# A change to a kernel

A Trainium2 kernel in Tile. Each change is traced through the code before it is run; then its result is given, and at the end why.

## The inputs

From the reference program:

~~~python
D_MODEL = 1024
BATCH = 1
SEQ = 512
DEPTH = 1
GRID_W = 64
CTX_LEN = 256
D_MIX = 2 * D_MODEL
SSD_WIDTH = D_MIX // 2
SSD_HEAD_DIM = 64
SSD_HEADS = SSD_WIDTH // SSD_HEAD_DIM
SSD_GROUPS = 2
SSD_HPG = SSD_HEADS // SSD_GROUPS
SSD_STATE = 128
SSD_CONV_CH = SSD_WIDTH + 2 * SSD_GROUPS * SSD_STATE
GDN_WIDTH = D_MIX - SSD_WIDTH
GDN_HEAD_DIM = 128
GDN_HEADS = GDN_WIDTH // GDN_HEAD_DIM
GDN_CONV_CH = 3 * GDN_WIDTH
N_DIR = 2
CONV_K = 5
CHUNK = 64
D_IN_PROJ = SSD_WIDTH + SSD_CONV_CH + N_DIR * SSD_HEADS + GDN_CONV_CH + GDN_WIDTH + 2 * N_DIR * GDN_HEADS
D_FF = ((8 * D_MODEL // 3 + 255) // 256) * 256
DEEPNORM_ALPHA = (2.0 * DEPTH) ** 0.25
DEEPNORM_BETA = (8.0 * DEPTH) ** -0.25
DT_MIN = 1e-3
DT_MAX = 1e-1
LN_EPS = 1e-5
RMS_EPS = 1e-6
kernel_name = "hymba_ssd_gdn_deepnorm_prefix_dit"
f32 = jnp.float32
_drawn_inputs = setup_inputs
def setup_inputs(seed: int = 0) -> dict:
    key = jax.random.key(seed)
    ks = iter(jax.random.split(key, 32))
    def nrm(shape, scale):
        return jax.random.normal(next(ks), shape, f32) * scale
    def dt_bias(shape):
        u = jax.random.uniform(next(ks), shape, f32)
        dt = jnp.exp(u * (math.log(DT_MAX) - math.log(DT_MIN)) + math.log(DT_MIN))
        return dt + jnp.log(-jnp.expm1(-dt))
    def a_log(shape):
        return jnp.log(jax.random.uniform(next(ks), shape, f32, 1.0, 16.0))
    L = DEPTH
    return {
        "x": nrm((BATCH, SEQ, D_MODEL), 1.0),
        "c": nrm((BATCH, D_MODEL), 1.0),
        "ctx": nrm((BATCH, CTX_LEN, D_MODEL), 1.0),
        "c_ctx": nrm((D_MODEL,), 1.0),
        "w_ada": nrm((L, D_MODEL, 6 * D_MODEL), D_MODEL ** -0.5),
        "b_ada": nrm((L, 6 * D_MODEL), 0.02),
        "w_in": nrm((L, D_MODEL, D_IN_PROJ), D_MODEL ** -0.5),
        "conv_w_ssd": nrm((L, CONV_K, SSD_CONV_CH), CONV_K ** -0.5),
        "conv_b_ssd": nrm((L, SSD_CONV_CH), 0.02),
        "dt_bias_ssd": dt_bias((L, N_DIR, SSD_HEADS)),
        "a_log_ssd": a_log((L, N_DIR, SSD_HEADS)),
        "d_skip_ssd": 1.0 + nrm((L, SSD_HEADS), 0.1),
        "norm_w_ssd": 1.0 + nrm((L, SSD_WIDTH), 0.1),
        "conv_w_gdn": nrm((L, CONV_K, GDN_CONV_CH), CONV_K ** -0.5),
        "dt_bias_gdn": dt_bias((L, N_DIR, GDN_HEADS)),
        "a_log_gdn": a_log((L, N_DIR, GDN_HEADS)),
        "norm_w_gdn": 1.0 + nrm((L, GDN_HEAD_DIM), 0.1),
        "w_out": nrm((L, D_MIX, D_MODEL), D_MIX ** -0.5 * DEEPNORM_BETA),
        "ln1_g": 1.0 + nrm((L, D_MODEL), 0.1),
        "ln1_b": nrm((L, D_MODEL), 0.02),
        "w_ffn_gate": nrm((L, D_MODEL, D_FF), D_MODEL ** -0.5),
        "w_ffn_up": nrm((L, D_MODEL, D_FF), D_MODEL ** -0.5),
        "w_ffn_down": nrm((L, D_FF, D_MODEL), D_FF ** -0.5 * DEEPNORM_BETA),
        "ln2_g": 1.0 + nrm((L, D_MODEL), 0.1),
        "ln2_b": nrm((L, D_MODEL), 0.02),
    }
def setup_inputs(seed=0):
    import zlib
    import numpy as np
    out = dict(_drawn_inputs(seed))
    spreads = {}
    factors = {'ctx': 3.531,
     'c_ctx': 2.747,
     'b_ada': 2.777,
     'conv_b_ssd': 8.0,
     'd_skip_ssd': 7.254,
     'norm_w_ssd': 2.721,
     'a_log_gdn': 12.173,
     'norm_w_gdn': 3.036,
     'ln1_b': 2.758,
     'ln2_b': 2.858}
    for name, (base, spread) in spreads.items():
        noise = np.random.default_rng([zlib.crc32(name.encode()), seed]).standard_normal(out[name].shape)
        drawn = base * np.exp(spread * noise) if base else spread * noise
        out[name] = __import__('jax').numpy.asarray(drawn.astype(out[name].dtype))
    for name, factor in factors.items():
        out[name] = (out[name] * factor).astype(out[name].dtype)
    return out
~~~

## The kernel

This version passes the check below. Parts that the changes do not touch are left out, as marked.

~~~python
import math
from contextlib import ExitStack
from itertools import chain
import concourse.bass as bass
import concourse.tile as tile
from concourse import mybir
from concourse._compat import with_exitstack
F32 = mybir.dt.float32
F32R = mybir.dt.float32r
AF = mybir.ActivationFunctionType
ALU = mybir.AluOpType
AX = mybir.AxisListType
D = 1024
SEQ = 512
CTX = 256
TOK = SEQ + CTX
KD = D // 128
DFF = 2816
KF = DFF // 128
# ... lines 20 to 33 left out
    ln1_g, ln1_b, w_ffn_gate, w_ffn_up, w_ffn_down, ln2_g, ln2_b, out, dump=None, stop=99,
):
    nc = tc.nc
    V, S, G, T = nc.vector, nc.scalar, nc.gpsimd, nc.tensor
    if dump is None:
        def dump(name, ap):
            pass
    const = ctx.enter_context(tc.tile_pool(name="const", bufs=1))
    wp = ctx.enter_context(tc.tile_pool(name="wp", bufs=2))
    dram = ctx.enter_context(tc.tile_pool(name="dram", bufs=1, space=bass.MemoryType.DRAM))
    mmps = ctx.enter_context(ExitStack())
    psm = mmps.enter_context(tc.tile_pool(name="psm", bufs=3, space=bass.MemoryType.PSUM))
    psa = mmps.enter_context(tc.tile_pool(name="psa", bufs=1, space=bass.MemoryType.PSUM))
    pst_ = mmps.enter_context(tc.tile_pool(name="pst_", bufs=1, space=bass.MemoryType.PSUM))
    psc = mmps.enter_context(tc.tile_pool(name="psc", bufs=1, space=bass.MemoryType.PSUM))
    def pa(shape, name):
        return psa.tile(shape, F32, tag="pa", name=name)
    def ptp(shape, name):
        return pst_.tile(shape, F32, tag="tp", name=name)
    def pch(shape, name, tag):
        return psc.tile(shape, F32, tag=tag, name=name)
    ident = const.tile([128, 128], F32, name="ident")
    G.memset(ident, 0.0)
    G.affine_select(out=ident, in_=ident, compare_op=ALU.not_equal, fill=1.0, base=0,
                    pattern=[[-1, 128]], channel_multiplier=1)
# ... lines 59 to 61 left out
        G.affine_select(out=t, in_=t, compare_op=ALU.is_ge, fill=fill, base=0,
                        pattern=[[1 if upper else -1, n]], channel_multiplier=-1 if upper else 1)
# ... lines 64 to 70 left out
    V.tensor_copy(out=grd64[0:64, 0, :], in_=grd_f[0:64, 0:64])
    V.tensor_copy(out=grd64[64:128, 0, :], in_=grd_b[64:128, 64:128])
    V.tensor_copy(out=grd64[0:64, 1, :], in_=grd_b[0:64, 0:64])
    V.tensor_copy(out=grd64[64:128, 1, :], in_=grd_f[64:128, 64:128])
    V.tensor_copy(out=grdA[0:64, :], in_=grd_f[0:64, 0:64])
    V.tensor_copy(out=grdA[64:128, :], in_=grd_f[64:128, 64:128])
    below = const.tile([128, 128], mybir.dt.uint8, name="below")
    V.tensor_scalar(out=below, in0=grd_f, scalar1=0.0, scalar2=None, op0=ALU.is_lt)
    mhalf = const.tile([128, 64], F32, name="mhalf")
    G.memset(mhalf, -0.5)
    mixer = ctx.enter_context(ExitStack())
    hstack = ctx.enter_context(ExitStack())
# ... lines 83 to 90 left out
    nw_ssd = vecs[:, 120:128]
    cw_gdn = vecs[:, 128:248].rearrange("p (s m) -> p s m", s=5)
    nw_gdn = vecs[:, 248:249]
    ln1c = vecs[:, 256:272].rearrange("p (a m) -> p a m", a=2)
    with tc.tile_pool(name="setup", bufs=1) as sp:
# ... lines 96 to 104 left out
        for t in range(6):
            src = x[0, t * 128:(t + 1) * 128, :] if t < 4 else ctxt[0, (t - 4) * 128:(t - 3) * 128, :]
# ... lines 107 to 120 left out
        V.tensor_copy(out=vecs[:, 0:249], in_=pv[:, 0:249])
        V.tensor_copy(out=vecs[:, 256:272], in_=pv[:, 256:272])
        xT = sp.tile([128, KD, TOK], F32, name="xT")
        for k in range(KD):
            pt = psm.tile([128, 512], F32, tag="mm", name="pt")
            pt2 = psm.tile([128, 256], F32, tag="mm", name="pt2")
            for t in range(6):
                dst = pt[:, t * 128:(t + 1) * 128] if t < 4 else pt2[:, (t - 4) * 128:(t - 3) * 128]
# ... lines 129 to 133 left out
        S.activation(out=s16, in_=c16, func=AF.Silu)
        pc = pa([128, 16], "pc")
        T.transpose(pc, s16, ident[0:16, 0:16])
        V.tensor_copy(out=sil, in_=pc)
        silc = const.tile([128, 8], F32, name="silc")
        V.tensor_copy(out=silc, in_=sil[:, 0:8])
# ... lines 140 to 151 left out
        V.tensor_tensor(out=mod.rearrange("p (g m) i -> p g m i", g=4),
                        in0=pmod.rearrange("p m (g r) -> p g m r", g=4)[:, :, :, 0:2],
                        in1=bada[:, 0:16].rearrange("p (g m) -> p g m", g=4).unsqueeze(3).to_broadcast([128, 4, 4, 2]),
                        op=ALU.add)
        V.tensor_scalar(out=mod[:, 8:16, :], in0=mod[:, 8:16, :], scalar1=1.0, scalar2=None, op0=ALU.add)
# ... lines 157 to 165 left out
    def load(src, kt=KD, n=128):
        w = wp.tile([128, kt, n], F32, tag="raw", bufs=3, name="raw")
        nc.sync.dma_start(out=w, in_=src)
        return w
    def split(raw, lo_eng):
        kt = raw.shape[1]
        n = raw.shape[2]
        hi = wp.tile([128, kt, n], F32R, tag="hi", bufs=2, name="hi")
        lo = wp.tile([128, kt, n], F32R, tag="lo", bufs=2, name="lo")
        S.copy(out=hi, in_=raw)
        lo_eng.tensor_tensor(out=lo, in0=raw, in1=hi.bitcast(F32), op=ALU.subtract)
        return hi, lo
    def mm3(ps, hi, lo, a_hi, a_lo, kt, first=True, last=True):
# ... lines 179 to 184 left out
    h_lat = ([hhi[:, k, 0:SEQ] for k in range(KD)], [hlo[:, k, 0:SEQ] for k in range(KD)])
    h_ctx = ([hhi[:, k, SEQ:TOK] for k in range(KD)], [hlo[:, k, SEQ:TOK] for k in range(KD)])
    def proj(raw, with_ctx, lo_eng=G):
        hi, lo = split(raw, lo_eng)
        pl = psm.tile([128, SEQ], F32, tag="mm", name="pl")
        mm3(pl, hi, lo, *h_lat, KD)
        pcx = None
        if with_ctx:
            pcx = psm.tile([128, CTX], F32, tag="mm", name="pcx")
# ... lines 194 to 201 stand in the diff
        s = src[:, 0:SEQ].rearrange("p (c t) -> p c t", t=64)
        op(d[:, 0:8:2, :], s[:, 0:4, :])
        for cc in range(4, 8):
            op(d[:, 2 * (7 - cc) + 1, :], s[:, cc, :])
        if with_ctx:
            d = dst[:, SEQ:TOK].rearrange("p (c t) -> p c t", t=64)
            s = src[:, SEQ:TOK].rearrange("p (c t) -> p c t", t=64)
# ... lines 209 to 228 left out
        S.activation(out=out, in_=in_, func=AF.Silu)
    def to_tok(srcT, nt, evac):
        for t0 in range(0, nt, 4):
            n = min(4, nt - t0)
            pt = ptp([128, n, 128], "ptok")
# ... lines 234 to 268 stand in the diff
        xtok, btok, bT, cT = r["xtok"], r["btok"], r["bT"], r["cT"]
# ... lines 270 to 283 stand in the diff
        V.tensor_tensor(out=cf, in0=cf, in1=bcv[:, 96 + 8 * g:104 + 8 * g].unsqueeze(1).to_broadcast([128, 4, 8]), op=ALU.add)
        yacc = r["yacc"] = sd.tile([128, 4, 512], F32, tag="yacc", name="yacc")
        for t in range(4):
            G.tensor_tensor(out=yacc[:, t, :].rearrange("p (h c) -> p h c", h=8), in0=x4[:, t], in1=b3(cf[:, t, :], 64), op=ALU.mult)
        cur = [None, None]
        orders = ([4, 5, 0, 1, 2, 3], [5, 4, 3, 2, 1, 0])
        for i in range(6):
# ... lines 291 to 297 stand in the diff
                                    in1=b3(eacs[:, d, t, hs], 64), op=ALU.mult)
                    G.tensor_tensor(out=yacc[:, t, :], in0=yacc[:, t, :], in1=yo, op=ALU.add)
                if i == 5:
                    continue
# ... lines 302 to 308 stand in the diff
                    S.copy(out=new, in_=pst)
                else:
                    V.tensor_tensor(out=new.rearrange("p (h c) -> p h c", h=8),
                                    in0=cur[d].rearrange("p (h c) -> p h c", h=8),
                                    in1=b3(decs[:, d, t, hs], 64), op=ALU.mult)
                    V.tensor_tensor(out=new, in0=new, in1=pst, op=ALU.add)
                cur[d] = new
            yield
    def ssd_intra(g, r):
        cbt, yacc = r["cbt"], r["yacc"]
        x4 = r["xtok"].rearrange("p t (h c) -> p t h c", h=8)
        hs = slice(8 * g, 8 * g + 8)
        msk = below.unsqueeze(1).to_broadcast([128, 8, 128])
        for t in range(4):
            rows_ = []
            for d in range(2):
                rb = sd.tile([128, 8, 128], F32, tag=f"rb{d}", bufs=2, name="rb")
                nc.sync.dma_start(out=rb.rearrange("p h l -> p (h l)"),
                                  in_=a_d[d, t, hs, :].rearrange("h l -> (h l)").unsqueeze(0).to_broadcast([128, 1024]))
                rows_.append(rb)
            rf, rb = rows_
            for j in range(8):
                S.activation(out=rf[:, j, :], in_=rf[:, j, :], func=AF.Identity, bias=nacs[:, t, 8 * g + j:8 * g + j + 1])
            G.tensor_tensor(out=rb, in0=rb, in1=b3(acs[:, 1, t, hs], 128), op=ALU.subtract)
            V.copy_predicated(rf, msk, rb)
            S.activation(out=rf, in_=rf, func=AF.Exp)
            V.tensor_tensor(out=rf, in0=rf, in1=cbt[:, t, :].unsqueeze(1).to_broadcast([128, 8, 128]), op=ALU.mult)
            G.tensor_tensor(out=rb, in0=rf, in1=b3(dtc[:, t, 16 + 8 * g:24 + 8 * g], 128), op=ALU.mult)
# ... lines 337 to 349 stand in the diff
            S.activation(out=zt[:, t, :], in_=yacc[:, t, :], func=AF.Square, accum_out=ss[:, t:t + 1])
        V.tensor_scalar(out=ss, in0=ss, scalar1=1.0 / 512, scalar2=RMS_EPS, op0=ALU.mult, op1=ALU.add)
        G.tensor_tensor(out=ss, in0=ss, in1=mhalf[:, 0:4], op=ALU.pow)
# ... lines 353 to 365 stand in the diff
    def perm_silu(acc, dlat, dctx):
        a = acc[:, 0:SEQ].rearrange("p (c t) -> p c t", t=64)
        silu(dlat[:, :, 0, :], a[:, 0:4, :])
        for cc in range(4, 8):
            silu(dlat[:, 7 - cc, 1, :], a[:, cc, :])
        if dctx is not None:
            a = acc[:, SEQ:TOK].rearrange("p (c t) -> p c t", t=64)
# ... lines 373 to 387 left out
    def gdn_proj(hg):
        for i in range(2):
            h = 2 * hg + i
            for nm, m in (("k", 8 + h), ("v", 16 + h), ("q", h)):
                pl, pcx = proj(load(win(QKV0 + 128 * m, 128)), nm != "q")
                acc = conv(pl, pcx, cw_gdn[:, :, m], None)
                src = cv.tile([128, 6, 128], F32, tag="chT", name="src")
                perm_silu(acc, halves(src[:, 0:4, :]), None if nm == "q" else halves(src[:, 4:6, :]))
                if nm == "q":
                    nc.scalar.dma_start(out=qT_d[h], in_=src[:, 0:4, :])
                    def ev(pt):
                        for j in range(4):
                            jk = cv.tile([128, 128], F32, tag="junk", bufs=1, name="jk")
                            S.activation(out=jk, in_=pt[:, j, :], func=AF.Square, accum_out=ssq[:, h, j:j + 1])
                    pairs_to_tok(src, 4, ev)
                else:
                    dst = cv.tile([128, 6, 128], F32, tag="dst", name="dst")
                    pairs_to_tok(src[:, 0:4, :], 4, lambda pt: S.copy(out=dst[:, 0:4, :], in_=pt))
                    pairs_to_tok(src[:, 4:6, :], 2, lambda pt: S.copy(out=dst[:, 4:6, :], in_=pt))
                    if nm == "k":
                        nc.scalar.dma_start(out=kT_d[h], in_=src)
                        for j in range(6):
                            jk = cv.tile([128, 128], F32, tag="junk", bufs=1, name="jk")
                            S.activation(out=jk, in_=dst[:, j, :], func=AF.Square, accum_out=ssk[:, h, j:j + 1])
                    nc.scalar.dma_start(out=(kt_d if nm == "k" else vt_d)[h], in_=dst)
                yield
    def gdn_load(hg):
        r = {"k": gp.tile([128, 2, 6, 128], F32, tag="kl", bufs=2, name="kl"),
             "q": gp.tile([128, 2, 4, 128], F32, tag="ql", bufs=2, name="ql")}
        nc.sync.dma_start(out=r["k"], in_=kT_d[2 * hg:2 * hg + 2].rearrange("h p j t -> p h j t"))
        nc.sync.dma_start(out=r["q"], in_=qT_d[2 * hg:2 * hg + 2].rearrange("h p j t -> p h j t"))
        return r
    def gdn_prep(hg, r):
# ... lines 421 to 424 left out
        V.tensor_scalar(out=sk, in0=sk, scalar1=RMS_EPS, scalar2=None, op0=ALU.add)
        G.tensor_tensor(out=r2, in0=sk, in1=mhalf[:, 0:12].rearrange("p (a b) -> p a b", a=2), op=ALU.pow)
        rb2 = r2.unsqueeze(2).to_broadcast([128, 2, 2, 6])
        beta = lb[:, 1, hs]
        c1 = gd.tile([128, 2, 2, 6], F32, tag="c1", bufs=2, name="c1")
# ... lines 430 to 432 left out
        V.tensor_tensor(out=c1, in0=rb2, in1=beta, op=ALU.mult)
        V.tensor_tensor(out=ee, in0=c1, in1=rb2, op=ALU.mult)
# ... lines 435 to 442 left out
        S.copy(out=er, in_=pe)
# ... lines 444 to 446 left out
        at = gd.tile([128, 32, 64], F32, tag="at", name="at")
# ... lines 448 to 452 left out
        V.tensor_tensor(out=a24, in0=a24, in1=b3(gsc[:, n0:n0 + 24], 64), op=ALU.subtract)
        V.tensor_tensor(out=a24, in0=a24, in1=grdA.unsqueeze(1).to_broadcast([128, 24, 64]), op=ALU.min)
# ... lines 455 to 464 left out
        S.activation(out=a24, in_=a24, func=AF.Exp)
        S.activation(out=qk, in_=qk, func=AF.Exp)
# ... lines 467 to 500 left out
        V.transpose(out=us.rearrange("p a b -> p b a"), in_=at[:, :, 0:32].rearrange("p n b -> p b n"))
# ... lines 502 to 512 left out
        V.transpose(out=rx.rearrange("p n b -> p b n"), in_=rr.rearrange("p a b -> p b a"))
        V.transpose(out=ry.rearrange("p n a -> p a n"), in_=rr)
# ... lines 515 to 517 left out
        for b0 in (0, 12):
            py = pa([128, 12, 32], "py1")
# ... lines 520 to 535 left out
            for ty in range(2):
                a, b = b0 + 6 * ty, b0 + 6 * ty + 6
                for hf in range(2):
                    s0, s1 = slice(64 * hf, 64 * hf + 32), slice(64 * hf + 32, 64 * hf + 64)
                    src = rx if ty == hf else ry
# ... lines 541 to 546 left out
        V.tensor_tensor(out=tt, in0=tt, in1=b3(c1.rearrange(fl), 64), op=ALU.mult)
        r["tt"] = tt.rearrange("p (h y j) t -> p h y j t", h=2, y=2)
        return r
    def gdn_chain(hg, r):
        n0 = 24 * hg
        hs = slice(2 * hg, 2 * hg + 2)
        oacc = gd.tile([128, 4, 2, 128], F32, tag="oacc", name="oacc")
# ... lines 554 to 556 left out
        lo, up = slice(0, 64), slice(64, 128)
        for si, (ty, j) in enumerate(STEPS):
# ... lines 559 to 590 left out
            for i in range(2):
                if not last:
                    if i == 0:
                        pDs = psc.tile([128, 2, 2, 128], F32, tag="pD", name="pD")
                    pD = pDs[:, i]
# ... lines 596 to 614 left out
            if lat and ty == Q_:
                G.tensor_tensor(out=oacc[:, j], in0=oacc[:, j], in1=oq, op=ALU.add)
        return oacc
    def gate_proj(h):
        pl, _ = proj(load(win(GATE0 + 128 * h, 128)), False)
        gT = cv.tile([128, 4, 128], F32, tag="chT", name="gT")
        perm_silu(pl, halves(gT), None)
        pt = ptp([128, 4, 128], "pgt")
        for j in range(4):
            T.transpose(pt[:, j, :], gT[:, j, :], ident)
# ... lines 625 to 631 stand in the diff
            for j in range(4):
                S.activation(out=jk, in_=oacc[:, j, i, :], func=AF.Square, accum_out=f[:, i, j:j + 1])
        fs = gd.tile([128, 2, 4], F32, tag="fs", name="fs")
        hs = slice(2 * hg, 2 * hg + 2)
        V.tensor_scalar(out=fs, in0=ssq[:, hs, :], scalar1=RMS_EPS, scalar2=128.0 * RMS_EPS, op0=ALU.add, op1=ALU.mult)
        V.scalar_tensor_tensor(out=f, in0=f, scalar=1.0 / 128, in1=fs, op0=ALU.mult, op1=ALU.add)
        G.tensor_tensor(out=f, in0=f, in1=mhalf[:, 0:8].rearrange("p (a b) -> p a b", a=2), op=ALU.pow)
        for i in range(2):
# ... lines 640 to 656 stand in the diff
            dump(f"yT{8 + h}", yT)
    def run(*gens):
        for g_ in gens:
            for _ in g_:
                pass
    def weave(*parts):
        live = [[0.5 / n, n, g_] for g_, n in parts]
        while live:
            e = min(live, key=lambda x_: x_[0])
            try:
                next(e[2])
# ... lines 668 to 675 stand in the diff
    cum_b = tri("cum_b", 1.0, 0.0, 128, False, sm)
    cumP = sm.tile([128, 128], F32, name="cumP")
    cumQ = sm.tile([128, 128], F32, name="cumQ")
    one_l = sm.tile([128, 128], F32, name="one_l")
    one_u = sm.tile([128, 128], F32, name="one_u")
    for t_ in (cumP, cumQ, one_l, one_u):
        G.memset(t_, 0.0)
    G.memset(one_l[0:64, :], 1.0)
    G.memset(one_u[64:128, :], 1.0)
    V.tensor_copy(out=cumP[0:64, 0:64], in_=cum_f[0:64, 0:64])
    V.tensor_copy(out=cumP[64:128, 64:128], in_=cum_b[64:128, 64:128])
    V.tensor_copy(out=cumQ[0:64, 0:64], in_=cum_b[0:64, 0:64])
    V.tensor_copy(out=cumQ[64:128, 64:128], in_=cum_f[64:128, 64:128])
    raws = wp.tile([128, KD, 128], F32, tag="raw", bufs=3, name="raws")
# ... lines 690 to 693 left out
    R = cv.tile([128, TOK], F32, tag="chT", name="R")[0:64]
    S.copy(out=R[:, 0:SEQ], in_=ps_l[0:64, :])
    V.tensor_copy(out=R[:, SEQ:TOK], in_=ps_c[0:64, :])
# ... lines 697 to 706 left out
    S.activation(out=aex, in_=bcv[:, 48:96], func=AF.Exp)
    V.tensor_scalar(out=aex, in0=aex, scalar1=-1.0, scalar2=None, op0=ALU.mult)
    Rp = cv.tile([128, TOK], F32, tag="chT", name="Rp")[0:64]
# ... lines 710 to 715 left out
    NS = 48
    xs_ = sm.tile([128, 6, NS], F32, tag="xs_", name="xs_")
    V.tensor_tensor(out=xs_[:, :, 0:32], in0=pn[:, :, 0:32],
                    in1=bcv[:, 0:32].unsqueeze(1).to_broadcast([128, 6, 32]), op=ALU.add)
    V.tensor_tensor(out=xs_[:, :, 32:48], in0=pp[:, :, 48:64],
                    in1=bcv[:, 32:48].unsqueeze(1).to_broadcast([128, 6, 16]), op=ALU.add)
# ... lines 722 to 725 left out
    V.tensor_scalar(out=e_, in0=xs_, scalar1=-1.0, scalar2=None, op0=ALU.mult)
    V.tensor_tensor(out=e_, in0=e_, in1=xs_, op=ALU.min)
    S.activation(out=e_, in_=e_, func=AF.Exp)
    V.tensor_scalar(out=z_, in0=e_, scalar1=2.0, scalar2=None, op0=ALU.add)
    V.reciprocal(out=z_, in_=z_)
    V.tensor_tensor(out=z_, in0=z_, in1=e_, op=ALU.mult)
    V.tensor_tensor(out=q_, in0=z_, in1=z_, op=ALU.mult)
    V.tensor_scalar(out=p_, in0=q_, scalar1=1.0 / 17.0, scalar2=None, op0=ALU.mult)
    for n in (15, 13, 11, 9, 7, 5, 3):
# ... lines 735 to 741 stand in the diff
    gl = sm.tile([128, 6, 2, 16], F32, tag="gl", name="gl")
    V.tensor_tensor(out=gl[:, :, 0, :], in0=spl[:, :, 32:48],
                    in1=aex[:, 32:48].unsqueeze(1).to_broadcast([128, 6, 16]), op=ALU.mult)
    S.activation(out=gl[:, :, 1, :], in_=pp[:, :, 32:48], func=AF.Exp, scale=-1.0)
    V.tensor_scalar(out=gl[:, :, 1, :], in0=gl[:, :, 1, :], scalar1=1.0, scalar2=None, op0=ALU.add)
    V.reciprocal(out=gl[:, :, 1, :], in_=gl[:, :, 1, :])
    lb = const.tile([128, 2, 8, 2, 6], F32, name="lb")
# ... lines 749 to 764 left out
    V.tensor_copy(out=gcol, in_=pg[:, 0, :])
    S.activation(out=decl, in_=pg[:, 1:3, :], func=AF.Exp)
    V.tensor_tensor(out=wend[0:64], in0=pg[0:64, 1, :], in1=gcol[0:64], op=ALU.subtract)
    V.tensor_tensor(out=wend[64:128], in0=pg[64:128, 2, :], in1=gcol[64:128], op=ALU.subtract)
# ... lines 769 to 793 left out
                    op=ALU.mult)
    pacs = pa([128, 2, 192], "pacs")
# ... lines 796 to 808 stand in the diff
    V.tensor_tensor(out=wdt.rearrange(f2), in0=pacs[:, 1, :], in1=acs.rearrange(f2), op=ALU.subtract)
    V.tensor_scalar(out=wdt, in0=wdt, scalar1=0.0, scalar2=None, op0=ALU.min)
    S.activation(out=wdt.rearrange(f2), in_=wdt.rearrange(f2), func=AF.Exp)
    V.tensor_tensor(out=wdt.rearrange("p d t h -> p t d h"), in0=wdt.rearrange("p d t h -> p t d h"),
                    in1=dtc.rearrange("p t (d h) -> p t d h", d=2), op=ALU.mult)
    dump("acs", acs)
    a_d = dram.tile([2, 4, 16, 128], F32, name="a_d")
    for d in range(2):
        par = pa([64, 128], "par")
        T.transpose(par, acs[:, d, 0:4, :].rearrange("p t h -> p (t h)"), ident)
        arw = sm.tile([64, 128], F32, tag="arw", bufs=2, name="arw")
# ... lines 820 to 873 stand in the diff
            w = pool.tile([128, D], F32, tag="wa2", bufs=2, name="wa2")
            nc.sync.dma_start(out=w, in_=w_ada[0, k * 128:(k + 1) * 128, seg * D:(seg + 1) * D])
            if k == 0:
                V.tensor_scalar(out=acc, in0=w, scalar1=silc[:, 0:1], scalar2=None, op0=ALU.mult)
            else:
                V.scalar_tensor_tensor(out=acc, in0=w, scalar=silc[:, k:k + 1], in1=acc, op0=ALU.mult, op1=ALU.add)
        if isinstance(row, int):
            pb = pst([128, 8], "pb8")
            for m in range(8):
                T.matmul(pb[:, m:m + 1], acc[:, m * 128:(m + 1) * 128], ones[:, 0:1], start=True, stop=True)
            V.tensor_tensor(out=mod2[:, row], in0=pb, in1=bada[:, 8 * seg:8 * seg + 8], op=ALU.add)
        else:
            for n in range(2):
# ... lines 887 to 894 stand in the diff
        hi = pool.tile([128, 2, 512], F32R, tag="hi", bufs=nb, name="whi")
        lo = pool.tile([128, 2, 512], F32R, tag="lo", bufs=nb, name="wlo")
        V.tensor_tensor(out=raw, in0=raw, in1=gate[:, n0:n0 + 512].unsqueeze(1).to_broadcast([128, 2, 512]), op=ALU.mult)
        split_to(raw, hi, lo, G)
        return hi, lo
    def split_to(raw, hi, lo, eng):
        S.copy(out=hi, in_=raw)
        eng.tensor_tensor(out=lo, in0=raw, in1=hi.bitcast(F32), op=ALU.subtract)
    def load_act(pool, kk):
        raw = wp.tile([128, SEQ], F32, tag="raw", bufs=3, name="yraw")
        nc.sync.dma_start(out=raw, in_=yT_d[kk])
        hi = pool.tile([128, SEQ], F32R, tag="yhi", bufs=2, name="yhi")
        lo = pool.tile([128, SEQ], F32R, tag="ylo", bufs=2, name="ylo")
        split_to(raw, hi, lo, G)
        return hi, lo
    def mmt(ps, ahi, alo, whi, wlo, first, last):
        T.matmul(ps, ahi, whi, start=first, stop=False)
        T.matmul(ps, ahi, wlo, start=False, stop=False)
        T.matmul(ps, alo, whi, start=False, stop=last)
    def tok(t):
        return slice(t * 128, (t + 1) * 128)
    def add_x1(ps, t, n):
        xs = x1[:, t, n * 512:(n + 1) * 512]
# ... lines 918 to 924 stand in the diff
                    yhi, ylo = load_act(fp, kk + q)
                    for t in range(4):
                        mmt(pss[t], yhi[:, tok(t)], ylo[:, tok(t)], whi[:, q], wlo[:, q], kk + q == k0, kk + q == k1 - 1)
            for t in range(4):
                add_x1(pss[t], t, n)
    def stats(t, n, st):
        V.bn_stats(out=st[:, n, :], in_=x1[:, t, n * 512:(n + 1) * 512])
    def rstd(st):
        mv = post.tile([128, 2], F32, tag="bmv", bufs=2, name="bmv")
        V.bn_aggr(out=mv, in_=st.rearrange("p a b -> p (a b)"))
        rs = post.tile([128, 1], F32, tag="brs", bufs=2, name="brs")
        V.tensor_scalar(out=rs, in0=mv[:, 1:2], scalar1=LN_EPS, scalar2=None, op0=ALU.add)
        G.tensor_tensor(out=rs, in0=rs, in1=mhalf[:, 0:1], op=ALU.pow)
        return mv[:, 0:1], rs
    def stat_tile():
# ... lines 940 to 980 stand in the diff
        stats(t, 0, st[t])
    for t in range(4):
        pw = psm.tile([128, 512], F32, tag="mm", name="pw")
        for kk in range(4):
            whi, wlo = wres[kk // 2]
            mmt(pw, om[kk][0][:, tok(t)], om[kk][1][:, tok(t)], whi[:, kk % 2], wlo[:, kk % 2], kk == 0, kk == 3)
        add_x1(pw, t, 1)
# ... lines 988 to 992 left out
        for k4 in range(2):
# ... lines 994 to 998 left out
            for q in range(4):
                k = 4 * k4 + q
                V.tensor_scalar(out=hb[:, q, :], in0=ph[:, q, :], scalar1=mod2[:, 0, k:k + 1], scalar2=mod2[:, 1, k:k + 1],
                                op0=ALU.mult, op1=ALU.add)
            S.copy(out=h2hi[:, 4 * k4:4 * k4 + 4, tok(t)], in_=hb)
            G.tensor_tensor(out=h2lo[:, 4 * k4:4 * k4 + 4, tok(t)], in0=hb, in1=h2hi[:, 4 * k4:4 * k4 + 4, tok(t)].bitcast(F32),
                            op=ALU.subtract)
    f2s.close()
# ... lines 1007 to 1014 stand in the diff
        return split(load(wsrc[0].rearrange("(k p) c -> p k c", p=128)[:, :, m * 128:(m + 1) * 128]), G)
    def ffn_mm(ps, hl, a, b):
        mm3(ps[:, a:b], *hl, [h2hi[:, k, a:b] for k in range(KD)], [h2lo[:, k, a:b] for k in range(KD)], KD)
    for m in range(KF):
        pgu = [psm.tile([128, SEQ], F32, tag="mm", name="pf") for _ in range(2)]
# ... lines 1020 to 1023 left out
        sg = fq.tile([128, SEQ], F32, tag="sg", bufs=2, name="sg")
        silu(sg, pgu[0])
        V.tensor_tensor(out=sg, in0=sg, in1=pgu[1], op=ALU.mult)
        S.copy(out=guhi[:, m, :], in_=sg)
        V.tensor_tensor(out=gulo[:, m, :], in0=sg, in1=guhi[:, m, :].bitcast(F32), op=ALU.subtract)
# ... lines 1029 to 1035 stand in the diff
            for t in range(4):
                V.tensor_tensor(out=x1[:, t, :], in0=x1[:, t, :], in1=lnr[0], op=ALU.mult)
                V.tensor_tensor(out=x1[:, t, :], in0=x1[:, t, :], in1=lnr[1], op=ALU.add)
# ... lines 1039 to 1045 stand in the diff
        held = []
        for kk in range(0, KF, 2):
            keep = n == 1 and kk >= KF - RES
            whi, wlo = slab(w_ffn_down[0], kk, n * 512, g2, rp if keep else wp, RES // 2 if keep else 2)
            if keep:
                held.append((kk, whi, wlo))
                continue
# ... lines 1053 to 1071 left out
def kernel(**inputs):
# ... lines 1073 to 1079 left out
    for name in _INS:
        a = _np.ascontiguousarray(inputs[name])
        arrays[f"in_{name}_dram"] = a
        args.append(nc.dram_tensor(f"in_{name}_dram", a.shape, _mybir.dt.from_np(a.dtype), kind="ExternalInput").ap())
    for i, (shape, dtype) in enumerate(_OUTS):
        dt = _mybir.dt.from_np(_np.dtype(dtype))
        args.append(nc.dram_tensor(f"out_{i}_dram", shape, dt, kind="ExternalOutput").ap())
# ... lines 1087 to 1090 left out
~~~

## The check

Each version is built for the chip and then run in the instruction-level simulator with its race detector on. The run must end, and the outputs must be finite and agree with the reference within bounds. A version can fail by a data race, a semaphore race, a deadlock, NaN or inf, wrong values, a read of memory that it has not written, or a refusal by the build. The simulator fills memory that was never written with NaN and refuses most reads of bytes that still belong to an earlier tile. Tile gives a tile its slot at its first write; tiles of one tag take their slots in the order in which the code first writes them, while other ready work may be reordered; a deadlock over slots is found when the kernel is built.

## Change 1, to the kernel above

~~~diff
--- before.py
+++ after.py
@@ -194,8 +194,8 @@
             mm3(pcx, hi, lo, *h_ctx, KD)
         return pl, pcx
     cv = hstack.enter_context(tc.tile_pool(name="cv", bufs=2, side="right"))
-    ssd_stack = ctx.enter_context(ExitStack())
-    sd = ssd_stack.enter_context(tc.tile_pool(name="sd", bufs=1))
+    gd = mixer.enter_context(tc.tile_pool(name="gd", bufs=1))
+    gp = mixer.enter_context(tc.tile_pool(name="gp", bufs=1))
     yT_d = dram.tile([16, 128, SEQ], F32, name="yT_d")
     def permuted(op, dst, src, with_ctx, dctx=None, sctx=None):
         d = dst[:, 0:SEQ].rearrange("p (c t) -> p c t", t=64)
@@ -234,35 +234,49 @@
             for t in range(n):
                 T.transpose(pt[:, t, :], srcT[:, (t0 + t) * 128:(t0 + t + 1) * 128], ident)
             evac(t0, n, pt)
-    def ssd_proj(g, r):
-        xtok = r["xtok"] = sd.tile([128, 6, 512], F32, tag="xtok", name="xtok")
-        bT = r["bT"] = sd.tile([128, TOK], F32, tag="bT", name="bT")
-        cT = r["cT"] = sd.tile([128, SEQ], F32, tag="cT", name="cT")
-        btok = r["btok"] = sd.tile([128, 6, 128], F32, tag="btok", name="btok")
+    bT_d = dram.tile([2, 128, TOK], F32, name="bT_d")
+    cT_d = dram.tile([2, 128, SEQ], F32, name="cT_d")
+    bt_d = dram.tile([2, 128, 6, 128], F32, name="bt_d")
+    xt_d = dram.tile([2, 128, 6, 512], F32, name="xt_d")
+    zt_d = dram.tile([2, 128, 4, 512], F32, name="zt_d")
+    def spill_tok(srcT, nt, dst_d):
+        dst = cv.tile([128, 6, 128], F32, tag="dst", name="dst")
+        to_tok(srcT, nt, lambda t0, n, p: S.copy(out=dst[:, t0:t0 + n, :], in_=p))
+        nc.scalar.dma_start(out=dst_d, in_=dst[:, 0:nt, :])
+    def ssd_proj(g):
         pl, pcx = proj(load(win(XBC0 + 1024 + 128 * g, 128)), True)
         m = 8 + g
+        bT = cv.tile([128, TOK], F32, tag="chT", name="bT")
         silu(bT, conv(pl, pcx, cw_ssd[:, :, m], cb_ssd[:, m:m + 1]))
-        to_tok(bT, 6, lambda t0, n, p: S.copy(out=btok[:, t0:t0 + n, :], in_=p))
+        nc.scalar.dma_start(out=bT_d[g], in_=bT)
+        spill_tok(bT, 6, bt_d[g])
         yield
         pl, pcx = proj(load(win(XBC0 + 1280 + 128 * g, 128)), False)
         m = 10 + g
+        cT = cv.tile([128, TOK], F32, tag="chT", name="cT")[:, 0:SEQ]
         silu(cT, conv(pl, None, cw_ssd[:, :, m], cb_ssd[:, m:m + 1])[:, 0:SEQ])
+        nc.scalar.dma_start(out=cT_d[g], in_=cT)
         yield
         for i in range(4):
             m = 4 * g + i
             pl, pcx = proj(load(win(XBC0 + 128 * m, 128)), True)
             xsT = cv.tile([128, TOK], F32, tag="chT", name="xsT")
             silu(xsT, conv(pl, pcx, cw_ssd[:, :, m], cb_ssd[:, m:m + 1]))
-            to_tok(xsT, 6, lambda t0, n, p: S.copy(out=xtok[:, t0:t0 + n, i * 128:(i + 1) * 128], in_=p))
+            spill_tok(xsT, 6, xt_d[g, :, :, i * 128:(i + 1) * 128])
             yield
-    def z_proj(g, r):
-        zt = r["zt"] = sd.tile([128, 4, 512], F32, tag="zt", name="zt")
+    def z_proj(g):
         for i in range(4):
             pl, _ = proj(load(win(Z0 + 512 * g + 128 * i, 128)), False)
-            zT = cv.tile([128, SEQ], F32, tag="chT", name="zT")
+            zT = cv.tile([128, TOK], F32, tag="chT", name="zT")[:, 0:SEQ]
             silu(zT, pl)
-            to_tok(zT, 4, lambda t0, n, p: S.copy(out=zt[:, :, i * 128:(i + 1) * 128], in_=p))
+            spill_tok(zT, 4, zt_d[g, :, :, i * 128:(i + 1) * 128])
             yield
+    def ssd_load(g, pool):
+        r = {"xtok": pool.tile([128, 6, 512], F32, name="xtok"), "bT": pool.tile([128, TOK], F32, name="bT"),
+             "cT": pool.tile([128, SEQ], F32, name="cT"), "btok": pool.tile([128, 6, 128], F32, name="btok")}
+        for nm, src in (("btok", bt_d), ("xtok", xt_d), ("bT", bT_d), ("cT", cT_d)):
+            nc.sync.dma_start(out=r[nm], in_=src[g])
+        return r
     def b3(ap, n):
         return ap.unsqueeze(2).to_broadcast([ap.shape[0], ap.shape[1], n])
     def ssd_states(g, r):
@@ -270,14 +284,14 @@
         hs = slice(8 * g, 8 * g + 8)
         x4 = xtok.rearrange("p t (h c) -> p t h c", h=8)
         cbt = r["cbt"] = sd.tile([128, 4, 128], F32, tag="cbt", name="cbt")
-        pcb = pa([128, 4, 128], "pcb")
+        pcb = ptp([128, 4, 128], "pcb")
         for t in range(4):
             T.matmul(pcb[:, t, :], bT[:, t * 128:(t + 1) * 128], cT[:, t * 128:(t + 1) * 128], start=True, stop=True)
         S.copy(out=cbt, in_=pcb)
         cbd = sd.tile([128, 4], F32, tag="cbd", name="cbd")
         cf = sd.tile([128, 4, 8], F32, tag="cf", name="cf")
         for t in range(4):
-            jk = cv.tile([128, 128], F32, tag="junk", bufs=1, name="jk")
+            jk = sd.tile([128, 128], F32, tag="jk", name="jk")
             V.tensor_tensor(out=jk, in0=cbt[:, t, :], in1=ident, op=ALU.mult)
             S.activation(out=jk, in_=jk, func=AF.Copy, accum_out=cbd[:, t:t + 1])
         V.tensor_tensor(out=cf, in0=dtc[:, 0:4, 16 + 8 * g:24 + 8 * g], in1=b3(cbd, 8), op=ALU.mult)
@@ -291,7 +305,7 @@
             for d in range(2):
                 t = orders[d][i]
                 if t < 4:
-                    po = pch([128, 512], "po", "c0")
+                    po = ptp([128, 512], "po")
                     T.matmul(po, cT[:, t * 128:(t + 1) * 128], cur[d], start=True, stop=True)
                     yo = sd.tile([128, 512], F32, tag="yo", bufs=2, name="yo")
                     V.tensor_tensor(out=yo.rearrange("p (h c) -> p h c", h=8), in0=po.rearrange("p (h c) -> p h c", h=8),
@@ -302,7 +316,7 @@
                 xw = sd.tile([128, 512], F32, tag="xw", bufs=2, name="xw")
                 V.tensor_tensor(out=xw.rearrange("p (h c) -> p h c", h=8), in0=x4[:, t],
                                 in1=b3(wdt[:, d, t, hs], 64), op=ALU.mult)
-                pst = pch([128, 512], "pst", "c1")
+                pst = psm.tile([128, 512], F32, tag="mm", name="pst")
                 T.matmul(pst, btok[:, t, :], xw, start=True, stop=True)
                 new = sd.tile([128, 512], F32, tag=f"st{d}", bufs=2, name="state")
                 if cur[d] is None:
@@ -337,13 +351,15 @@
             for j in range(8):
                 S.activation(out=rf[:, j, :], in_=rf[:, j, :], func=AF.Copy, scale=dtc[:, t, 8 * g + j:8 * g + j + 1])
             V.copy_predicated(rf, msk, rb)
-            pd = pch([128, 512], "pd", "pD")
+            pd = psm.tile([128, 512], F32, tag="mm", name="pd")
             for j in range(8):
                 T.matmul(pd[:, j * 64:(j + 1) * 64], rf[:, j, :], x4[:, t, j, :], start=True, stop=True)
             V.tensor_tensor(out=yacc[:, t, :], in0=yacc[:, t, :], in1=pd, op=ALU.add)
             yield
-    def ssd_finish(g, r):
-        yacc, zt = r["yacc"], r["zt"]
+    def ssd_finish(g, r, keep=None):
+        yacc = r["yacc"]
+        zt = sd.tile([128, 4, 512], F32, tag="zt", name="zt")
+        nc.sync.dma_start(out=zt, in_=zt_d[g])
         ss = sd.tile([128, 4], F32, tag="ss", name="ss")
         for t in range(4):
             G.tensor_tensor(out=yacc[:, t, :], in0=yacc[:, t, :], in1=zt[:, t, :], op=ALU.mult)
@@ -353,13 +369,19 @@
         for t in range(4):
             V.tensor_scalar(out=yacc[:, t, :], in0=yacc[:, t, :], scalar1=ss[:, t:t + 1], scalar2=None, op0=ALU.mult)
         for i in range(4):
-            py = pa([128, 4, 128], "py")
+            py = psm.tile([128, 4, 128], F32, tag="mm", name="py")
             for t in range(4):
                 T.transpose(py[:, t, :], yacc[:, t, i * 128:(i + 1) * 128], ident)
+            py = py.rearrange("p t c -> p (t c)")
+            w = nw_ssd[:, 4 * g + i:4 * g + i + 1]
+            if keep is not None:
+                S.activation(out=keep[:, i, 0], in_=py, func=AF.Copy, scale=w)
+                V.scalar_tensor_tensor(out=keep[:, i, 1], in0=py, scalar=w, in1=keep[:, i, 0].bitcast(F32),
+                                       op0=ALU.mult, op1=ALU.subtract)
+                continue
             yT = sd.tile([128, SEQ], F32, tag="yT", bufs=2, name="yT")
-            S.activation(out=yT, in_=py.rearrange("p t c -> p (t c)"), func=AF.Copy, scale=nw_ssd[:, 4 * g + i:4 * g + i + 1])
+            S.activation(out=yT, in_=py, func=AF.Copy, scale=w)
             nc.scalar.dma_start(out=yT_d[4 * g + i], in_=yT)
-            dump(f"yT{4 * g + i}", yT)
     o_d = dram.tile([4, 128, 4, 2, 128], F32, name="o_d")
     ssq = const.tile([128, 8, 4], F32, name="ssq")
     ssk = const.tile([128, 8, 6], F32, name="ssk")
@@ -625,7 +647,7 @@
         gt = cv.tile([128, 4, 128], F32, tag="dst", name="gt")
         S.copy(out=gt, in_=pt)
         nc.scalar.dma_start(out=gate_d[h], in_=gt)
-    def gdn_finish(hg, oacc, keep=None):
+    def gdn_finish(hg, oacc):
         f = gd.tile([128, 2, 4], F32, tag="f", name="f")
         jk = gd.tile([128, 128], F32, tag="fx", name="jk")
         for i in range(2):
@@ -640,17 +662,12 @@
             h = 2 * hg + i
             gt = gd.tile([128, 4, 128], F32, tag="fx", name="gt")
             nc.sync.dma_start(out=gt, in_=gate_d[h])
-            pT = pa([128, 8, 64], "poT")
+            pT = pch([128, 8, 64], "poT", "c0")
             for j in range(4):
                 V.scalar_tensor_tensor(out=oacc[:, j, i, :], in0=oacc[:, j, i, :], scalar=f[:, i, j:j + 1], in1=gt[:, j, :],
                                        op0=ALU.mult, op1=ALU.mult)
                 T.transpose(pT[:, j:8 - j:7 - 2 * j, :], oacc[:, j, i, :], ident)
             pT = pT.rearrange("p c t -> p (c t)")
-            if keep is not None:
-                S.activation(out=keep[:, i, 0], in_=pT, func=AF.Copy, scale=nw_gdn)
-                V.scalar_tensor_tensor(out=keep[:, i, 1], in0=pT, scalar=nw_gdn, in1=keep[:, i, 0].bitcast(F32),
-                                       op0=ALU.mult, op1=ALU.subtract)
-                continue
             yT = gd.tile([128, SEQ], F32, tag="fx", name="oT")
             S.activation(out=yT, in_=pT, func=AF.Copy, scale=nw_gdn)
             nc.scalar.dma_start(out=yT_d[8 + h], in_=yT)
@@ -668,8 +685,7 @@
                 e[0] += 1.0 / e[1]
             except StopIteration:
                 live.remove(e)
-    S0, S1 = {}, {}
-    run(ssd_proj(0, S0))
+    run(gdn_proj(0))
     smstack = ctx.enter_context(ExitStack())
     sm = smstack.enter_context(tc.tile_pool(name="sm", bufs=1))
     cum_f = tri("cum_f", 1.0, 0.0, 128, True, sm)
@@ -735,7 +751,7 @@
         V.scalar_tensor_tensor(out=p_, in0=p_, scalar=1.0 / n, in1=q_, op0=ALU.add, op1=ALU.mult)
     V.scalar_tensor_tensor(out=p_, in0=p_, scalar=1.0, in1=z_, op0=ALU.add, op1=ALU.mult)
     V.tensor_scalar(out=xs_, in0=xs_, scalar1=0.0, scalar2=None, op0=ALU.max)
-    spl = sd.tile([128, 6, NS], F32, name="spl")
+    spl = const.tile([128, 6, NS], F32, name="spl")
     V.scalar_tensor_tensor(out=spl, in0=p_, scalar=2.0, in1=xs_, op0=ALU.mult, op1=ALU.add)
     dump("spl", spl)
     dtc = spl[:, :, 0:32]
@@ -796,13 +812,13 @@
     T.matmul(pacs[:, 0, 0:96], cum_f, las[:, 0].rearrange("p t h -> p (t h)"), start=True, stop=True)
     T.matmul(pacs[:, 0, 96:192], cum_b, las[:, 1].rearrange("p t h -> p (t h)"), start=True, stop=True)
     T.matmul(pacs[:, 1, :], ones, las.rearrange("p d t h -> p (d t h)"), start=True, stop=True)
-    acs = sd.tile([128, 2, 6, 16], F32, name="acs")
-    eacs = sd.tile([128, 2, 6, 16], F32, name="eacs")
-    decs = sd.tile([128, 2, 6, 16], F32, name="decs")
-    wdt = sd.tile([128, 2, 6, 16], F32, name="wdt")
+    acs = const.tile([128, 2, 6, 16], F32, name="acs")
+    eacs = const.tile([128, 2, 6, 16], F32, name="eacs")
+    decs = const.tile([128, 2, 6, 16], F32, name="decs")
+    wdt = const.tile([128, 2, 6, 16], F32, name="wdt")
     f2 = "p d t h -> p (d t h)"
     V.tensor_copy(out=acs.rearrange(f2), in_=pacs[:, 0, :])
-    nacs = sd.tile([128, 6, 16], F32, name="nacs")
+    nacs = const.tile([128, 6, 16], F32, name="nacs")
     V.tensor_scalar(out=nacs, in0=acs[:, 0], scalar1=-1.0, scalar2=None, op0=ALU.mult)
     S.activation(out=eacs.rearrange(f2), in_=pacs[:, 0, :], func=AF.Exp)
     S.activation(out=decs.rearrange(f2), in_=pacs[:, 1, :], func=AF.Exp)
@@ -820,54 +836,33 @@
         V.tensor_copy(out=arw, in_=par)
         nc.sync.dma_start(out=a_d[d].rearrange("t h l -> (t h) l"), in_=arw)
     smstack.close()
-    weave((chain(z_proj(0, S0), gdn_proj(0)), 10), (chain(ssd_states(0, S0), ssd_intra(0, S0)), 10))
-    ssd_finish(0, S0)
-    run(ssd_proj(1, S1))
-    weave((chain(z_proj(1, S1), gdn_proj(1)), 10), (chain(ssd_states(1, S1), ssd_intra(1, S1)), 10))
-    ssd_finish(1, S1)
-    ssd_stack.close()
-    if stop <= 2:
-        return
-    gd = mixer.enter_context(tc.tile_pool(name="gd", bufs=1))
-    gp = mixer.enter_context(tc.tile_pool(name="gp", bufs=1))
     kdz = [gd.tile([128, 2, 2, 128], F32, name=f"kdz{i}") for i in range(3)]
     for t_ in kdz:
         G.memset(t_, 0.0)
-    R0, R1 = gdn_load(0), gdn_load(1)
-    gdn_prep(0, R0)
-    oa = gdn_chain(0, R0)
-    gdn_prep(1, R1)
-    run(gdn_proj(2), gdn_proj(3))
-    for h in range(4):
-        gate_proj(h)
-    R2 = gdn_load(2)
-    gdn_finish(0, oa)
-    oa = gdn_chain(1, R1)
-    gdn_prep(2, R2)
-    for h in range(4, 8):
-        gate_proj(h)
-    gdn_finish(1, oa)
-    R3 = gdn_load(3)
-    oa = gdn_chain(2, R2)
-    gdn_prep(3, R3)
-    gdn_finish(2, oa)
-    hstack.close()
-    post = ctx.enter_context(tc.tile_pool(name="post", bufs=1, side="right"))
-    x1 = post.tile([128, 4, D], F32, name="x1")
-    for t in range(4):
-        nc.sync.dma_start(out=x1[:, t, :], in_=x[0, t * 128:(t + 1) * 128, :])
-    mod2 = post.tile([128, 2, 8], F32, name="mod2")
-    f1 = ctx.enter_context(ExitStack())
-    fp = f1.enter_context(tc.tile_pool(name="fp", bufs=1, side="right"))
-    ohl = fp.tile([128, 2, 2, SEQ], F32R, name="ohl")
-    oa = gdn_chain(3, R3)
-    gdn_finish(3, oa, ohl)
-    if stop <= 3:
-        return
+    def gates(a, b):
+        for h in range(a, b):
+            gate_proj(h)
+            yield
+    R = gdn_load(0)
+    gdn_prep(0, R)
+    run(gdn_proj(1))
+    fills = [chain(gdn_proj(2), gates(0, 2), ssd_proj(0)), chain(gdn_proj(3), gates(2, 4), ssd_proj(1)),
+             chain(gates(4, 6), z_proj(0)), chain(gates(6, 8), z_proj(1))]
+    for hg in range(4):
+        oa = gdn_chain(hg, R)
+        if hg < 3:
+            R = gdn_load(hg + 1)
+            gdn_prep(hg + 1, R)
+        run(fills[hg])
+        if hg == 3:
+            hstack.close()
+        gdn_finish(hg, oa)
     def bc_row(pool, nm, src):
         t = pool.tile([128, D], F32, tag=nm, name=nm)
         nc.sync.dma_start(out=t, in_=src.to_broadcast([128, D]))
         return t
+    def pch1(shape, name):
+        return pch(shape, name, "c1")
     def ada_segment(pool, seg, row, pst):
         acc = pool.tile([128, D], F32, tag="aacc", name="aacc")
         for k in range(KD):
@@ -887,8 +882,27 @@
                 pb = pst([128, 512], "pb")
                 T.matmul(pb, ones, acc[:, n * 512:(n + 1) * 512], start=True, stop=True)
                 V.tensor_tensor(out=row[:, n * 512:(n + 1) * 512], in0=row[:, n * 512:(n + 1) * 512], in1=pb, op=ALU.add)
+    ssd_stack = ctx.enter_context(ExitStack())
+    sd = ssd_stack.enter_context(tc.tile_pool(name="sd", bufs=1, side="right"))
+    S0 = ssd_load(0, sd)
+    run(ssd_states(0, S0), ssd_intra(0, S0))
+    mixer.close()
+    post = ctx.enter_context(tc.tile_pool(name="post", bufs=1))
+    x1 = post.tile([128, 4, D], F32, name="x1")
+    for t in range(4):
+        nc.sync.dma_start(out=x1[:, t, :], in_=x[0, t * 128:(t + 1) * 128, :])
+    mod2 = post.tile([128, 2, 8], F32, name="mod2")
+    f1 = ctx.enter_context(ExitStack())
+    fp = f1.enter_context(tc.tile_pool(name="fp", bufs=1))
+    yhl = fp.tile([128, 4, 2, SEQ], F32R, name="yhl")
+    S1 = ssd_load(1, fp)
+    run(ssd_states(1, S1), ssd_intra(1, S1))
+    ssd_finish(0, S0)
+    ssd_finish(1, S1, yhl)
+    if stop <= 3:
+        return
     g1 = bc_row(fp, "g1", b_ada[:, 2 * D:3 * D])
-    ada_segment(fp, 2, g1, ptp)
+    ada_segment(fp, 2, g1, pch1)
     def slab(w2d, k0, n0, gate, pool, nb):
         raw = wp.tile([128, 2, 512], F32, tag="raw", bufs=3, name="raw")
         nc.sync.dma_start(out=raw, in_=w2d[k0 * 128:(k0 + 2) * 128, n0:n0 + 512].rearrange("(k p) c -> p k c", p=128))
@@ -918,7 +932,7 @@
         V.tensor_tensor(out=xs, in0=xs, in1=ps, op=ALU.add)
     def out_part(k0, k1):
         for n in range(2):
-            pss = [psm.tile([128, 512], F32, tag="mm", name="pw") for _ in range(3)] + [ptp([128, 512], "pw")]
+            pss = [pch([128, 512], "pw", g_) for g_ in ("c0", "c1", "pD")] + [pa([128, 512], "pw")]
             for kk in range(k0, k1, 2):
                 whi, wlo = slab(w_out[0], kk, n * 512, g1, wp, 2)
                 for q in range(2):
@@ -940,41 +954,33 @@
         return post.tile([128, 2, 6], F32, tag="bst", bufs=4, name="bst")
     for t in range(4):
         V.tensor_scalar(out=x1[:, t, :], in0=x1[:, t, :], scalar1=ALPHA, scalar2=None, op0=ALU.mult)
-    out_part(0, 8)
-    ada_segment(fp, 3, 1, ptp)
-    ada_segment(fp, 4, 0, ptp)
+    out_part(8, 16)
+    ada_segment(fp, 3, 1, pch1)
+    ada_segment(fp, 4, 0, pch1)
     V.tensor_scalar(out=mod2[:, 0], in0=mod2[:, 0], scalar1=1.0, scalar2=None, op0=ALU.add)
     tmc = post.tile([128, 8], F32, name="tmc")
     V.tensor_tensor(out=tmc, in0=ln1c[:, 1], in1=mod2[:, 0], op=ALU.mult)
     V.tensor_tensor(out=mod2[:, 1], in0=mod2[:, 1], in1=tmc, op=ALU.add)
     V.tensor_tensor(out=mod2[:, 0], in0=mod2[:, 0], in1=ln1c[:, 0], op=ALU.mult)
-    out_part(8, 12)
-    mixer.close()
+    out_part(0, 4)
+    ssd_stack.close()
     mmps.close()
     psm = ctx.enter_context(tc.tile_pool(name="psm2", bufs=5, space=bass.MemoryType.PSUM))
     psa = ctx.enter_context(tc.tile_pool(name="psa2", bufs=3, space=bass.MemoryType.PSUM))
     h2s = ctx.enter_context(ExitStack())
-    h2p = h2s.enter_context(tc.tile_pool(name="h2p", bufs=1))
+    h2p = h2s.enter_context(tc.tile_pool(name="h2p", bufs=1, side="right"))
     h2hi = h2p.tile([128, KD, SEQ], F32R, name="h2hi")
     h2lo = h2p.tile([128, KD, SEQ], F32R, name="h2lo")
     f2s = ctx.enter_context(ExitStack())
-    fq2 = f2s.enter_context(tc.tile_pool(name="fp2", bufs=1))
-    om = []
-    for kk in (12, 13):
-        hi = fq2.tile([128, SEQ], F32R, tag=f"ohi{kk}", name="ohi")
-        lo = fq2.tile([128, SEQ], F32R, tag=f"olo{kk}", name="olo")
-        raw = wp.tile([128, SEQ], F32, tag="raw", bufs=3, name="yraw")
-        nc.sync.dma_start(out=raw, in_=yT_d[kk])
-        split_to(raw, hi, lo, G)
-        om.append((hi, lo))
-    om += [(ohl[:, i, 0], ohl[:, i, 1]) for i in range(2)]
+    fq2 = f2s.enter_context(tc.tile_pool(name="fp2", bufs=1, side="right"))
+    om = [(yhl[:, i, 0], yhl[:, i, 1]) for i in range(4)]
     pss = [psm.tile([128, 512], F32, tag="mm", name="pw") for _ in range(4)]
     for kk in range(0, 4, 2):
-        whi, wlo = slab(w_out[0], 12 + kk, 0, g1, wp, 2)
+        whi, wlo = slab(w_out[0], 4 + kk, 0, g1, wp, 2)
         for q in range(2):
             for t in range(4):
                 mmt(pss[t], om[kk + q][0][:, tok(t)], om[kk + q][1][:, tok(t)], whi[:, q], wlo[:, q], kk + q == 0, kk + q == 3)
-    wres = [slab(w_out[0], 12 + kk, 512, g1, fq2, 2) for kk in range(0, 4, 2)]
+    wres = [slab(w_out[0], 4 + kk, 512, g1, fq2, 2) for kk in range(0, 4, 2)]
     st = [stat_tile() for _ in range(4)]
     for t in range(4):
         add_x1(pss[t], t, 0)
@@ -1007,8 +1013,8 @@
     f1.close()
     def paf(shape, name):
         return psa.tile(shape, F32, tag="pa", name=name)
-    dn = ctx.enter_context(tc.tile_pool(name="dn", bufs=1, side="right"))
-    fq = ctx.enter_context(tc.tile_pool(name="fq", bufs=1, side="right"))
+    dn = ctx.enter_context(tc.tile_pool(name="dn", bufs=1))
+    fq = ctx.enter_context(tc.tile_pool(name="fq", bufs=1))
     guhi = fq.tile([128, KF, SEQ], F32R, name="guhi")
     gulo = fq.tile([128, KF, SEQ], F32R, name="gulo")
     def ffn_slab(wsrc, m):
@@ -1029,7 +1035,7 @@
         if m == 2:
             g2 = bc_row(dn, "g2", b_ada[:, 5 * D:6 * D])
             lnr = [bc_row(dn, "ln0", ln1_g), bc_row(dn, "ln1", ln1_b)]
-            with tc.tile_pool(name="ad5", bufs=1, side="right") as ad5:
+            with tc.tile_pool(name="ad5", bufs=1) as ad5:
                 ada_segment(ad5, 5, g2, paf)
             for r_ in lnr:
                 V.tensor_scalar(out=r_, in0=r_, scalar1=ALPHA, scalar2=None, op0=ALU.mult)
@@ -1039,7 +1045,7 @@
             lnr = [bc_row(dn, "ln0", ln2_g), bc_row(dn, "ln1", ln2_b)]
     h2s.close()
     RES = 8
-    rp = ctx.enter_context(tc.tile_pool(name="rp", bufs=1))
+    rp = ctx.enter_context(tc.tile_pool(name="rp", bufs=1, side="right"))
     st = [stat_tile() for _ in range(4)]
     for n in range(2):
         pss = [psm.tile([128, 512], F32, tag="mm", name="pd2") for _ in range(4)]
~~~

### Trace

1. Hunks, in order.
 - Pools: `sd` leaves the left side. `gd`, `gp` (bufs=1) open in `mixer` early.
 - `ssd_proj`, `z_proj`: results go through `cv` tags `chT`/`dst` to DRAM `bT_d`, `cT_d`, `bt_d`, `xt_d`, `zt_d`. `ssd_load` reads four of them back.
 - `ssd_states`: `pcb`, `po` move to PSUM tag `tp`, `pst` to `mm`, `jk` to `sd`.
 - `ssd_intra`: `pd` moves to `mm`.
 - `ssd_finish`: loads `zt` itself, puts `py` in `mm`, has a `keep` path.
 - `gdn_finish`: no `keep`, `poT` on `c0`.
 - `spl`, `acs`, `eacs`, `decs`, `wdt`, `nacs` move to `const`.
 - Main order: GDN first with `fills`, then SSD group 0, `mixer.close()`, `post`/`fp`, SSD group 1, both finishes.
 - `out_part`: banks `c0`, `c1`, `pD`, `pa`; ranges 8..16 and 0..4, then 4..7 out of `yhl`.
 - `h2p`, `fp2`, `dn`, `fq`, `ad5`, `rp` swap sides.

2. Are the spills written in full before they are read? `bT_d[g]` gets [128,768]. `cT_d[g]` gets [128,512], because `cT` is a `[:, 0:SEQ]` slice. `bt_d[g]` gets 6x128 via `dst[:, 0:6, :]`. `xt_d[g]` gets columns 0..127, 128..255, 256..383, 384..511 for i = 0..3. `zt_d[g]` gets `dst[:, 0:4, :]` for four i. In `to_tok` with nt=6 the trips are t0=0,n=4 and t0=4,n=2, so dst 0..5 is full. `ssd_load(0, sd)` comes after all of `fills`, and `ssd_load` shapes match. The DRAM tiles come from the pool, so Tile's tracking orders the two DMAs. Closed.

3. Do the GDN loads have producers? `gdn_load(0)` follows `run(gdn_proj(0))`. Trip hg=0 loads heads 2 and 3, produced by `run(gdn_proj(1))` before the loop. hg=1 loads heads 4 and 5 from `fills[0]`. hg=2 loads heads 6 and 7 from `fills[1]`. Gates: finish 0 reads heads 0 and 1 (`gates(0, 2)`), finish 1 reads 2 and 3, finish 2 reads 4 and 5, finish 3 reads 6 and 7. All are traced by `run(fills[hg])` before `gdn_finish(hg, oa)`. Closed.

4. Slots in the GDN loop: `oacc` has one slot. Chain 0, finish 0, chain 1, finish 1 alternate, so its last reader is traced before the next first write. `kl`/`ql` have two slots; in trip 0 loads 0 and 1 are live, and load 2 comes after chain 1, past all uses of load 0. `poT` on `c0` follows chain hg and precedes chain hg+1. Parts of `gdn_chain` are left out, but nothing printed crosses here.

5. Are the new operands legal? In `keep`, `S.activation(out=keep[:, i, 0], in_=py ...)` reads PSUM and writes SBUF. The `scalar_tensor_tensor` has one PSUM tensor `py` and one SBUF tensor `keep[:, i, 0]`, within the Trainium skill's PSUM rule of at most one PSUM tensor input for VectorE. `w` is a [128,1] pointer scalar. No GpSimd instruction gains a PSUM operand: `yo` and `yacc` are SBUF. PSUM tiles stay at 512 fp32, one bank, and 3+1+1+3 = 8 banks. Closed.

6. Space where the new pools meet, per partition.
 - `sd`: S0 loads 12288+3072+2048+3072 = 20480; `cbt` 2048, `jk` 512, `yacc` 8192, `yo` 4096, `xw` 4096, states 8192, `rb0`/`rb1` 16384, `zt` 8192, `yT` 4096. Sum 76288 plus small tiles.
 - `fp`: S1 20480, `yhl` 16384, `g1` 4096, `aacc` 4096, `wa2` 8192, `yhi`/`ylo` 8192 = 61440.
 - `x1` 16384; `wp` 12288+8192+8192 = 28672.
 The total is 182784 before `const` and small tiles, against about 208 KiB. Some 30000 bytes remain for `const`, whose printed members are small and grow by 1152+4x768+384 = 4608. The `gd`/`cv` totals cannot be formed from the printed lines.

7. Pool nesting: `sd` sits on the right after `hstack.close()`. `mixer.close()` frees the left, where `post` then `fp` stack. `ssd_stack.close()` precedes `h2p`, then `fp2`, both on the right. `f2s.close()`, `f1.close()`, `h2s.close()` each pop the top of their side. Closed.

8. Slot life of `sd` tags across the two groups. The unchanged line is `yacc = r["yacc"] = sd.tile([128, 4, 512], F32, tag="yacc", name="yacc")`, in a pool with `bufs=1`: one slot. The traced order is:
 - states(0), intra(0): yacc0 written and accumulated;
 - states(1): `G.tensor_tensor(out=yacc[:, t, :]...` is the first write of yacc1;
 - intra(1): adds into yacc1;
 - `ssd_finish(0, S0)`: `yacc = r["yacc"]` is yacc0, multiplied by `zt`, scaled, and transposed into `py`.
 So yacc0's last readers are traced after yacc1's first write, with one slot. Does the S1 data live elsewhere? `S1 = ssd_load(1, fp)` moves only `xtok`, `bT`, `cT`, `btok`; `yacc` still comes from `sd`.

9. Could the scheduler escape by running finish(0) early, as ready work? Its `zt` and `ss` are first tiles of their tags, so the multiply, Square and pow can go ahead. The transposes need `py = psm.tile(..., tag="mm")`, 3 slots, and first writes within `mm` keep code order. Ahead of `py` stand the `pst` tiles of states(1) and four `pd` tiles of intra(1).
 - `pst`, i = 0..4, two per trip: released by the state copy or add, which do not read yacc1.
 - `pd` t=0,1,2 can take the three slots at best. Each is released only after `V.tensor_tensor(out=yacc[:, t, :], in0=yacc[:, t, :], in1=pd, op=ALU.add)`, on yacc1.
 - `pd` t=3 needs one of those slots, and `py` needs to come after it.
 The cycle: yacc1 waits for yacc0's release; that needs the `py` transposes; they wait behind `pd`3; it waits for the add of `pd`0 into yacc1; that waits for yacc1's slot. No order of ready work breaks it.

10. A second route confirms it. `po` has the single `tp` slot and `yo` two slots, drained by `G.tensor_tensor(out=yacc[:, t, :], ..., in1=yo)` into yacc1, so states(1) also stalls on later trips. The states start at i=2 with t=0 and t=3 for `po`, two per trip over four trips: eight `yo` tiles against two slots.

11. Remaining places: `out_part(8, 16)` reads `yT_d[8..15]` from `gdn_finish`; `out_part(0, 4)` reads `yT_d[0..3]` from finish(0); `yhl` holds 4..7, matched by `slab(w_out[0], 4 + kk, ...)`. The sets cover 16 blocks once. `ada_segment` on `c1` alternates with `pss` groups that finish first. Nothing fails there.

12. Weighing: the data routing is consistent and the formed space sum fits. The one-slot `yacc`, held by group 0 across all of group 1, closes a slot cycle on every schedule. It should be found when the kernel is built, before any value is computed. The remaining doubt is the unseen `gd`/`cv`/`sm` space total. The forecast is a deadlock.

Verdict before the run: it deadlocks (chance of passing: 4 in 100).

### Result

The version deadlocked.

~~~text
DeadlockException: Deadlock detected!
Tile yacc_8029 (needed by I-8030, InstTensorTensor from kernel.py::301) is waiting for a slot of tag 'yacc' (without tag= or offset=, a tile's tag is its name) of pool 'sd' (bufs=1); all of that tag's slots are held by yacc_7726.
Tile yo_8086 (needed by I-8087, InstTensorTensor from kernel.py::311) is waiting for a slot of tag 'yo' (without tag= or offset=, a tile's tag is its name) of pool 'sd' (bufs=2); all of that tag's slots are held by yo_8062, yo_8074.
Tile po_8096 (needed by I-8097, InstMatmult from kernel.py::309) is waiting for a slot of tag 'tp' of pool 'pst_' (bufs=1); all of that tag's slots are held by po_8084.
Tile state_8129 (needed by I-8130, InstTensorTensor from kernel.py::325) is waiting for a slot of tag 'st1' of pool 'sd' (bufs=2); all of that tag's slots are held by state_8081, state_8105.
Tile pd_8240 (needed by I-8241, InstMatmult from kernel.py::356) is waiting for a slot of tag 'mm' of pool 'psm' (bufs=3); all of that tag's slots are held by pd_8168, pd_8204, pst_8127.
If the tiles on a line above must be live at the same time, raise bufs= for their tag or give some of them another tag.
  line 1093, in kernel: with _tile.TileContext(nc) as tc:
~~~

## Trying a fix

Steps 8 and 9 found it: yacc_8029 is group 1's accumulator, yacc_7726 group 0's, held for the late `ssd_finish(0, S0)`. The yo, po, state and pd lines are its backlog. Tracing that finish before `ssd_states(1, S1)` frees the slot; a second slot would cost 8192 bytes.

~~~diff
--- before.py
+++ after.py
@@ -897,6 +897,6 @@
     yhl = fp.tile([128, 4, 2, SEQ], F32R, name="yhl")
     S1 = ssd_load(1, fp)
+    ssd_finish(0, S0)
     run(ssd_states(1, S1), ssd_intra(1, S1))
-    ssd_finish(0, S0)
     ssd_finish(1, S1, yhl)
     if stop <= 3:
~~~

The four `py` tiles of group 0 now precede group 1's `pst` and `pd` in tag `mm`, so yacc0 is read out before yacc1's first write and needs nothing from group 1. The single `zt` and `ss` slots also alternate cleanly, and no bytes are added. The arithmetic and the `yT_d` blocks stay the same. A second fault hidden by the failed build, such as a space total resting on left-out lines, is the remaining risk; a pass is likely. Chance of passing: 84 in 100.

The patched version passed the check.

The patch cures the fault: group 0's finish no longer depends on group 1, and the version passed, though it was not run on a chip. The run bears out the order of the one-slot tags, and that no second fault was hidden behind the build's stop. What it gives up is only the change's late place for `ssd_finish(0, S0)`; the pools, spills and GDN-first order stay.

## Why change 1 failed

The deciding rules are the check's: a tile gets its slot at its first write, and tiles of one tag are first written in code order. Other ready work may be reordered, but not past a slot that it needs. The kernel before the change was protected by its order: `ssd_finish(0, S0)` stood before `run(ssd_proj(1, S1))`, hence before group 1's `yacc`.

On a chip. The build stops while the instructions are being ordered, so no program exists and nothing reaches a chip.

The trace in hindsight. The forecast of a deadlock was right. Step 8 found the one-slot `yacc` crossed by group 1, and step 9 decided it by showing why `py` cannot go ahead.

Recounted: `sd` comes to 76288 bytes without its small tiles, `fp` to 61440 and the total to 182784, leaving about 30000 of about 208 KiB. There are eight `yo` tiles from i=2 to 5 and eight PSUM banks.

The message refines step 9, which allows three `pd` tiles at best: two hold slots and pst_8127 holds the third, so step 10's stall reaches tag `mm` as well.

The space doubt in steps 6 and 12 is settled by the patched version, which has the same pools and passed. Step 4 rested partly on left-out lines of `gdn_chain`.

To carry over. When a change moves a tile's last reader past the next group's first write of the same tag, and the tag has no other slot free, check whether that reader could still run first. Follow every tag it needs, PSUM tags included, for tiles of the later group that come before it in code order.
